# A change to a kernel

A Trainium2 kernel in raw Bass. Each change is traced through the code before it is run; then its result is given, and at the end why.

## The inputs

From the reference program:

~~~python
D_MODEL = 1024
BATCH = 1
SEQ = 256
DEPTH = 2
DEC_BATCH = 8
DEC_SEQ = 4
PAST_LEN = 2048
PAGE_SIZE = 128
MIX_WIDTH = D_MODEL
CONV_WIDTH = MIX_WIDTH // 2
CONV_K = 3
DN_HEADS = 4
DN_HEAD_DIM = (MIX_WIDTH - CONV_WIDTH) // DN_HEADS
DN_WIDTH = DN_HEADS * DN_HEAD_DIM
DN_CONV_K = 4
DN_CHUNK = 64
D_FF = 2816
N_EXPERTS = 8
TOP_K = 2
D_EXPERT = D_FF // 2
N_DENSE = (DEPTH + 1) // 2
N_MOE = DEPTH // 2
DEEPNORM_ALPHA = (2.0 * DEPTH) ** 0.25
DEEPNORM_BETA = (8.0 * DEPTH) ** -0.25
LN_EPS = 1e-5
RMS_EPS = 1e-6
OFF_CB = 0
OFF_CC = OFF_CB + CONV_WIDTH
OFF_CH = OFF_CC + CONV_WIDTH
OFF_QKV = OFF_CH + CONV_WIDTH
OFF_Z = OFF_QKV + 3 * DN_WIDTH
OFF_BETA = OFF_Z + DN_WIDTH
OFF_A = OFF_BETA + DN_HEADS
P_TOTAL = OFF_A + DN_HEADS
kernel_name = 'hymba_conv_gdn_deepnorm_adaln_step'
F32 = jnp.float32
_drawn_inputs = setup_inputs
def setup_inputs(seed: int = 0) -> dict:
    key = jax.random.key(seed)
    ks = jax.random.split(key, 32)
    nrm = jax.random.normal
    d = D_MODEL
    dt = jnp.exp(jax.random.uniform(ks[10], (DEPTH, DN_HEADS), F32, np.log(1e-3), np.log(1e-1)))
    return {
        'x_prompt': nrm(ks[0], (BATCH, SEQ, d), F32),
        'x_sample': nrm(ks[1], (DEC_BATCH, DEC_SEQ, d), F32),
        'state_conv': nrm(ks[2], (DEPTH, DEC_BATCH, CONV_K - 1, CONV_WIDTH), F32),
        'state_dn_conv': nrm(ks[3], (DEPTH, DEC_BATCH, DN_CONV_K - 1, 3 * DN_WIDTH), F32),
        'state_dn': 0.1 * nrm(ks[4], (DEPTH, DEC_BATCH, DN_HEADS, DN_HEAD_DIM, DN_HEAD_DIM), F32),
        'c_prompt': nrm(ks[5], (BATCH, d), F32),
        'c_sample': nrm(ks[6], (DEC_BATCH, d), F32),
        'w_in': nrm(ks[7], (DEPTH, d, P_TOTAL), F32) * d ** -0.5,
        'conv_w': nrm(ks[8], (DEPTH, CONV_K, CONV_WIDTH), F32) * CONV_K ** -0.5,
        'dn_conv_w': nrm(ks[9], (DEPTH, DN_CONV_K, 3 * DN_WIDTH), F32) * DN_CONV_K ** -0.5,
        'a_log': jnp.log(jax.random.uniform(ks[11], (DEPTH, DN_HEADS), F32, 1.0, 16.0)),
        'dt_bias': dt + jnp.log(-jnp.expm1(-dt)),
        'dn_norm_w': 1.0 + 0.02 * nrm(ks[12], (DEPTH, DN_HEAD_DIM), F32),
        'w_out': nrm(ks[13], (DEPTH, MIX_WIDTH, d), F32) * MIX_WIDTH ** -0.5 * DEEPNORM_BETA,
        'w_ada': nrm(ks[14], (DEPTH, d, 6 * d), F32) * d ** -0.5 * 0.2,
        'b_ada': 0.02 * nrm(ks[15], (DEPTH, 6 * d), F32),
        'ln_g': 1.0 + 0.02 * nrm(ks[16], (DEPTH, 2, d), F32),
        'ln_b': 0.02 * nrm(ks[17], (DEPTH, 2, d), F32),
        'w_ff_gate': nrm(ks[18], (N_DENSE, d, D_FF), F32) * d ** -0.5,
        'w_ff_up': nrm(ks[19], (N_DENSE, d, D_FF), F32) * d ** -0.5,
        'w_ff_down': nrm(ks[20], (N_DENSE, D_FF, d), F32) * D_FF ** -0.5 * DEEPNORM_BETA,
        'w_router': nrm(ks[21], (N_MOE, d, N_EXPERTS), F32) * d ** -0.5,
        'b_router': 0.01 * nrm(ks[22], (N_MOE, N_EXPERTS), F32),
        'w_exp_gate': nrm(ks[23], (N_MOE, N_EXPERTS, d, D_EXPERT), F32) * d ** -0.5,
        'w_exp_up': nrm(ks[24], (N_MOE, N_EXPERTS, d, D_EXPERT), F32) * d ** -0.5,
        'w_exp_down': nrm(ks[25], (N_MOE, N_EXPERTS, D_EXPERT, d), F32) * D_EXPERT ** -0.5 * DEEPNORM_BETA,
    }
def setup_inputs(seed=0):
    import zlib
    import numpy as np
    out = dict(_drawn_inputs(seed))
    spreads = {}
    factors = {'dn_norm_w': 7.359, 'b_router': 4.078}
    for name, (base, spread) in spreads.items():
        noise = np.random.default_rng([zlib.crc32(name.encode()), seed]).standard_normal(out[name].shape)
        drawn = base * np.exp(spread * noise) if base else spread * noise
        out[name] = jnp.asarray(drawn.astype(out[name].dtype))
    for name, factor in factors.items():
        out[name] = (out[name] * factor).astype(out[name].dtype)
    return out
~~~

## The kernel

This version passes the check below. Parts that the changes do not touch are left out, as marked.

~~~python
from contextlib import ExitStack
import concourse.bass as bass
from concourse import mybir
F32 = mybir.dt.float32
F32R = mybir.dt.float32r
ALU = mybir.AluOpType
ACT = mybir.ActivationFunctionType
AX_X = mybir.AxisListType.X
P = 128
D = 1024
KT = D // P
NP_ = 256
NSEQ = 8
NT = 4
NS = NSEQ * NT
N = NP_ + NS
DEPTH = 2
CW = 512
CT = CW // P
H = 4
QT = 3 * H
CK, DK = 3, 4
CE = NP_ + CK - 1 + NSEQ * (NT + CK - 1)
DE = NP_ + DK - 1 + NSEQ * (NT + DK - 1)
DS0 = NP_ + DK - 1
CS0 = NP_ + CK - 1
PTOT = 3592
FF = 2816
FT = FF // P
NE = 8
DX = FF // 2
XT = DX // P
QTR = KT // 2
ALPHA = (2.0 * DEPTH) ** 0.25
LN_EPS = 1e-5
RMS_EPS = 1e-6
NU = 9
DEC = 8
C1U = [1, 3, 5, 7, 8]
BLK = 2048
RAW = 6
SPLIT = 2
W_IN = [('k', 8), ('k', 9), ('q', 6), ('q', 7), ('v', 10), ('v', 11),
        ('z', 12), ('z', 13), ('c', 2), ('h', 4), ('c', 3), ('h', 5), ('b', 0), ('b', 1)]
ADA_CB = 6 * D // 512
LEVELS = [2, 4, 8, 16, 32, 64]
GRP = {'A': (2, 3, [0, 1, 2, 3]), 'B': (6, 7, [4, 5, 6, 7]), 'C': (2, 3, [8])}
XCB = -(-DX // 256)
XUP = 2 * XCB
XD_K = [6, XT - 6]
XDB = D // 256
XB = XUP + 2 * XDB
XRAW = 8
XSPLIT = 4
TT = 96
NTT = N // TT
DENSE = 2
CAPS = [min(N, 2 * N // (r + 1)) for r in range(NE)]
CAPS = [c + c % 2 for c in CAPS]
SLOTS = []
SLOT_OFF = {}
for _r in range(DENSE, NE):
    SLOT_OFF[_r] = sum(w_ for _, _, w_ in SLOTS)
    _parts = -(-CAPS[_r] // P)
    for _i in range(_parts):
        SLOTS.append((_r, SLOT_OFF[_r] + _i * (CAPS[_r] // _parts), CAPS[_r] // _parts))
NSLOT = sum(w_ for _, _, w_ in SLOTS)
TILES = {r: [i for i, t in enumerate(SLOTS) if t[0] == r] for r in range(DENSE, NE)}
WMAX = max(CAPS[DENSE:])
UG_CUT = (0, 336, NSLOT)
CHUNK = [4, 4, 3]
DOWN = [(0, 0), (0, 1), (1, 0), (1, 1), (0, 2), (1, 2)]
SUP = 4 * len(CHUNK)
SB = SUP + len(DOWN)
def x_blocks():
    out = []
    for r in range(NE):
        if r < DENSE:
            for b in range(XB):
                if b < XUP:
                    out.append((r, b, KT, min(256, DX - b // 2 * 256)))
                else:
                    out.append((r, b, XD_K[b % 2], 256))
        else:
            for b in range(SB):
                if b < SUP:
                    out.append((r, b, 4, CHUNK[b // 4] * P))
                else:
                    out.append((r, b, CHUNK[DOWN[b - SUP][1]], 512))
    return out
def chunks_of(n_):
    return sum(len(TILES[DENSE + x // len(CHUNK)]) for x in range(n_))
def halves_of(n_):
    return sum(len(TILES[DENSE + x // 2]) for x in range(n_))
XG = x_blocks()
NX = len(XG)
XFIRST = [next(g for g, t in enumerate(XG) if t[0] == r) for r in range(NE)]
def steps_of():
    s = [('start',), ('params',)]
    early = [(0, c) for c in range(ADA_CB)] + [(1, c) for c in range(4)]
    late = [(1, c) for c in range(4, ADA_CB)]
    ada = list(early)
    last = []
    def more_ada(n=1):
        for _ in range(n):
            if ada:
                a = ada.pop(0)
                if last:
                    s.append(('adaT', *last.pop()))
                s.append(('ada', *a))
                last.append(a)
    def flush():
        if last:
            s.append(('adaT', *last.pop()))
    def tile(l, m, t):
        s.append(('pt', l, m, t))
    for l in range(DEPTH):
        if l == 0:
            more_ada(4)
            flush()
        else:
            assert not ada
            ada += late
        fill = [(m, t) for m in range(6, 14) for t in range(2)]
        def filler(n=1):
            for _ in range(n):
                tile(l, *fill.pop(0))
        def cv(g, h):
            s.append(('cv', l, g, h))
        def solve(k, lev):
            s.append((k, l, lev, 'A'))
            s.append((k, l, lev, 'B'))
            if lev == 2:
                s.append((k, l, lev, 'C'))
        def one(*names):
            for name in names:
                s.append((name, l))
        one('st_in')
        s.append(('u', l, 0))
        if l > 0:
            more_ada(2)
        one('st_cp', 'ba')
        tile(l, 0, 0)
        one('ba2')
        tile(l, 0, 1)
        cv('k', 0)
        one('gb')
        tile(l, 1, 0)
        cv('k', 1)
        one('gc')
        tile(l, 1, 1)
        cv('k', 2)
        one('gs')
        cv('k', 3)
        tile(l, 2, 0)
        s.append(('ss', l, 'k'))
        tile(l, 2, 1)
        s.append(('norm', l, 'k'))
        one('gx')
        cv('q', 0)
        tile(l, 3, 0)
        one('kk')
        cv('q', 1)
        more_ada()
        tile(l, 3, 1)
        cv('q', 2)
        one('tokk')
        cv('q', 3)
        one('mt')
        tile(l, 4, 0)
        one('tm')
        s.append(('ss', l, 'q'))
        tile(l, 4, 1)
        solve('X', 2)
        cv('v', 0)
        s.append(('norm', l, 'q'))
        tile(l, 5, 0)
        solve('Y', 2)
        cv('v', 1)
        tile(l, 5, 1)
        solve('X', 4)
        one('gi')
        more_ada()
        solve('Y', 4)
        cv('v', 2)
        one('att', 'xs')
        cv('v', 3)
        filler()
        solve('X', 8)
        one('qd')
        filler()
        solve('Y', 8)
        s.append(('st_out', l, 0))
        if l == 0:
            more_ada()
        else:
            filler()
        solve('X', 16)
        s.append(('st_out', l, 1))
        filler()
        solve('Y', 16)
        s.append(('st_out', l, 2))
        one('sd_in')
        more_ada()
        solve('X', 32)
        one('v8')
        filler()
        solve('Y', 32)
        if l == 0:
            more_ada()
        else:
            filler()
        solve('X', 64)
        filler()
        solve('Y', 64)
        if l == 0:
            more_ada()
        filler()
        one('tokv')
        if l == 0:
            more_ada()
            filler(2)
        filler()
        one('wt')
        filler()
        one('c0')
        filler()
        one('c1')
        if l == 0:
            more_ada()
            filler()
        filler()
        one('c2')
        if l == 0:
            filler()
        filler()
        one('on')
        s.append(('su', l, 0))
        filler()
        one('og')
        s.append(('su', l, 1))
        filler(len(fill))
        one('cs_out')
        for m in range(4):
            for t in range(2):
                s.append(('wo', l, m, t))
            if m == 0:
                one('sd_out')
            if m == 1 or (l == 0 and m == 2):
                more_ada()
        s.append(('lnm', l, 0))
        more_ada()
        s.append(('lnv', l, 0))
        more_ada(1 if l == 0 else 99)
        flush()
        s.append(('u', l, 1))
        s.append(('ffn', l) if l % 2 == 0 else ('moe', l))
        s += [('lnm', l, 1), ('lnv', l, 1)]
    assert not ada and not last
    s.append(('out',))
    return s
STEPS = steps_of()
OUT_BANKS = (0, 1, 2, 3, 6, 7)
def banks_of(step):
    k = step[0]
    one = lambda *b: {x: 1 for x in b}
    if k == 'start':
        return one(*range(8))
    if k == 'params':
        return one(0, 1, 2)
    if k == 'ada':
        return one(4)
    if k == 'adaT':
        return one(5)
    if k in ('ba', 'ba2'):
        return one(7)
    if k == 'st_in':
        return one(6)
    if k in ('pt', 'wo'):
        return one(step[3])
    if k in ('ss', 'gc', 'on'):
        return one(2, 3, 6, 7)
    if k == 'st_out':
        return one(5)
    if k == 'cs_out':
        return one(6)
    if k == 'tokk':
        return one(2, 3, 6)
    if k == 'tokv':
        return one(7, 2, 3)
    if k == 'att':
        return one(6, 7, 2)
    if k == 'kk':
        return one(3, 6, 7)
    if k == 'mt':
        return one(2, 3, 6)
    if k == 'X':
        return one(GRP[step[3]][0])
    if k == 'Y':
        return one(*(GRP[step[3]][:2] if step[2] < 64 else GRP[step[3]][1:2]))
    if k == 'wt':
        return one(2, 3, 6)
    if k == 'c0':
        return one(7, 2, 3)
    if k == 'c1':
        return one(6, 3)
    if k == 'c2':
        return one(7, 2, 3)
    if k == 'su':
        return one(2, 3, 6, 7)
    if k == 'lnm':
        return one(6)
    if k == 'lnv':
        return one(7)
    if k == 'out':
        return one(*OUT_BANKS)
    return {}
def positions():
    n = m = a = 0
    out = []
    for s in STEPS:
        out.append((n, m, a))
        if s[0] == 'ada':
            n, a = n + 2, a + 2
        elif s[0] in ('pt', 'wo') and s[3] == 0:
            n = n + 1
        elif s[0] == 'ffn':
            n, m = n + FFN_BLOCKS, m + FFN_BLOCKS
    return out
UP_CB = FF // 256
UP_ROUNDS = UP_CB // 3
DOWN_K = [8, 8, 6]
FFN_BLOCKS = 2 * UP_CB + 12
POS = positions()
W_SLOT = {_s[:3]: _p[0] % RAW for _s, _p in zip(STEPS, POS) if _s[0] in ('pt', 'wo') and _s[3] == 0}
W_TURN = {_s[:3]: _p[0] // RAW for _s, _p in zip(STEPS, POS) if _s[0] in ('pt', 'wo') and _s[3] == 0}
SPLITS = []
for _s, (_n, _m, _a) in zip(STEPS, POS):
    if _s[0] == 'ffn':
        SPLITS += [(_n + _b, BLK) for _b in range(2 * UP_CB)]
        SPLITS += [(_n + 2 * UP_CB + _b, DOWN_K[_b % 3] * 256) for _b in range(12)]
F0 = next(p[1] for t, p in zip(STEPS, POS) if t[0] == 'ffn')
BY_DVE = [F0 <= x < F0 + FFN_BLOCKS for x in range(len(SPLITS))]
def lo_of(m):
    return ("lo_made_dve" if BY_DVE[m] else "lo_made"), BY_DVE[:m + 1].count(BY_DVE[m])
LOADS = []
_f = [0] * 8
for _s, (_n, _m, _a) in zip(STEPS, POS):
    if _s[0] == 'ada':
        LOADS += [('ada', _a), ('ada', _a + 1)]
    elif _s[0] in ('pt', 'wo') and _s[3] == 0:
        LOADS.append(('tile', _f[1] + 1))
    elif _s[0] == 'ffn':
        LOADS += [('lo', _m + _b) for _b in range(FFN_BLOCKS)]
    for _b, _k in banks_of(_s).items():
        _f[_b] += _k
def slot_freed(slot):
    kind, v = LOADS[max(x for x in range(len(LOADS)) if x % RAW == slot)]
    if kind == 'lo':
        return lo_of(v)
    return ("bank_full1", v) if kind == 'tile' else ("ada_used", v + 1)
M_END = FFN_BLOCKS
def rep(ap, at, n):
    a = ap.unsqueeze(at)
    shape = list(a.shape)
    shape[at] = n
    return a.broadcast_to(shape)
def program(nc, ins, outs, steps=None):
    steps = STEPS if steps is None else steps
    with ExitStack() as ctx:
        def sb(name, shape, dt=F32):
            return ctx.enter_context(nc.sbuf_tensor(name, shape, dt))
        sems = {}
        def S(name):
            if name not in sems:
                sems[name] = ctx.enter_context(nc.semaphore(name))
            return sems[name]
        bank = [ctx.enter_context(nc.psum_tensor(f"bank{i}", [P, 512], F32)) for i in range(8)]
        full = [S(f"bank_full{i}") for i in range(8)]
        read = [S(f"bank_read{i}") for i in range(8)]
        raw = sb("raw", [P, RAW, BLK])
        raw_at = nc.sbuf_base - 4 * RAW * BLK
        hi = [sb(f"hi{i}", [P, BLK], F32R) for i in range(SPLIT)]
        hi_at = nc.sbuf_base - 4 * SPLIT * BLK
        lo = [sb(f"lo{i}", [P, BLK], F32R) for i in range(SPLIT)]
        lo_at = nc.sbuf_base - 4 * SPLIT * BLK
        xT = sb("xT", [P, KT, N])
        UH = sb("UH", [P, KT, N], F32R)
        uh_at = nc.sbuf_base - 4 * KT * N
        um_at = nc.sbuf_base
        UL = sb("UL", [P, KT, N], F32R)
        UM = nc.alloc_sbuf_tensor_at("UM", [P, KT, N], F32, offset=um_at)
        ul_at = nc.sbuf_base - 4 * KT * N
        mod = sb("mod", [P, 2, 6 * KT, 1 + NSEQ])
        pT = sb("pT", [P, 3, P])
        ident = sb("ident", [P, P])
        ones = sb("ones", [P, P])
        tri = sb("tri", [P, P])
        eps = sb("eps", [P, 3])
        mask_at = (nc.sbuf_base + 63) // 64 * 64
        tri4 = sb("tri4", [P, P])
        blk4 = sb("blk4", [P, P])
        lows = sb("lows", [P, P])
        lows4 = sb("lows4", [P, P])
        lev = {s: sb(f"lev{s}", [P, P]) for s in [1] + LEVELS}
        lev1T = sb("lev1T", [P, P])
        sel = sb("sel", [P, 1 + NSEQ])
        mask8 = sb("mask8", [P, NSEQ])
        hm = sb("hm", [P, H])
        cT = sb("cT", [P, KT, 32])
        par = sb("par", [P, 2, 2, NU])
        wba = sb("wba", [P, 2, KT, 32])
        small = sb("small", [P, 256])
        adas = sb("adas", [P, 512])
        pb = sb("pb", [P, N + P])
        KV8 = sb("KV8", [P, 2, P])
        CSC = sb("CSC", [P, CT, 2 * (1 + NSEQ)])
        splits = sum(FFN_BLOCKS for x in steps if x[0] == 'ffn')
        base = nc.sbuf_base
        base = (base + 63) // 64 * 64
        limit = nc.sbuf_usable_end
        def at(name, off, shape, dt=F32):
            n = 1
            for x in shape[1:]:
                n *= x
            assert base + 4 * (off + n) <= limit, (name, base + 4 * (off + n) - limit)
            return nc.alloc_sbuf_tensor_at(name, shape, dt, offset=base + 4 * off)
        U = P * NU
        o = 0
        EXT_O = o; o += 4096
        QKV_O = o; o += QT * N
        CH_O = o; o += CT * CE
        Z_O = o; o += H * N
        T_O = o; o += U
        TT_O = o; o += U
        ATT_O = o; o += U
        KD_O = o; o += U
        VB_O = o; o += U
        R_O = o; o += 5 * P
        WT_O = o; o += 4 * P
        WQ_O = o; o += 2 * P
        QD_O = o; o += 4 * P
        SP_O = o; o += 4 * P
        CB_O = o; o += (4 * DE + 7) // 8 * 8
        EG_O = o; o += 5 * P
        CT_O = o; o += 2 * KT
        EXT = at("EXT", EXT_O, [P, QT, DE])
        SD = at("SD", EXT_O, [P, NSEQ, H, P])
        QKV = at("QKV", QKV_O, [P, QT, N])
        M = nc.alloc_sbuf_tensor_at("M", [P, NU, P], F32, offset=uh_at)
        MT = nc.alloc_sbuf_tensor_at("MT", [P, NU, P], F32, offset=uh_at + 4 * U)
        V = at("V", QKV_O + 2 * U, [P, NU, P])
        OT = at("OT", QKV_O, [P, H, N])
        RBO = at("RBO", QKV_O + U, [P, H, N])
        CH = at("CH", CH_O, [P, CT, CE])
        Z = at("Z", Z_O, [P, H, N])
        Tm = at("Tm", T_O, [P, NU, P])
        GS = nc.alloc_sbuf_tensor_at("GS", [P, NU, P], F32, offset=lo_at)
        TTm = at("TTm", TT_O, [P, NU, P])
        GI = nc.alloc_sbuf_tensor_at("GI", [P, NU, P], F32, offset=lo_at + 4 * BLK)
        U32 = at("U32", T_O, [P, KT, N])
        NST = nc.alloc_sbuf_tensor_at("NST", [3 * 9, QT * P], F32, offset=hi_at + 4 * BLK)
        NSC = at("NSC", T_O, [2 * 9, CT * P])
        ATT = at("ATT", ATT_O, [P, NU, P])
        RB = at("RB", ATT_O, [P, H, N])
        SIN = nc.alloc_sbuf_tensor_at("SIN", [3 * NSEQ, QT * P + CW], F32, offset=hi_at + 4 * BLK)
        SQQ = nc.alloc_sbuf_tensor_at("SQQ", [P, H, N], F32, offset=hi_at + 4 * BLK)
        KD = at("KD", KD_O, [P, NU, P])
        SQ = at("SQ", KD_O, [P, H, N])
        VB = at("VB", VB_O, [P, NU, P])
        GU = at("GU", VB_O, [P, NU, P])
        VX = at("VX", VB_O, [P, NSEQ, P])
        R = at("R", R_O, [P, 5, P])
        WT = at("WT", WT_O, [P, H, P])
        WQ = at("WQ", WQ_O, [P, 2, P])
        QD = at("QD", QD_O, [P, H, P])
        SP = at("SP", SP_O, [P, H, P])
        CB = at("CB", CB_O, [P, 4, DE])
        WM = nc.alloc_sbuf_tensor_at("WM", [P, H, NSEQ, 36], F32, offset=lo_at)
        QM = nc.alloc_sbuf_tensor_at("QM", [P, H, NSEQ, 36], F32, offset=lo_at + 4 * BLK)
        X = nc.alloc_sbuf_tensor_at("X", [P, NU, P], F32, offset=hi_at)
        SQO = at("SQO", CB_O, [P, H, N])
        EG = at("EG", EG_O, [P, 5, P])
        CTM = nc.alloc_sbuf_tensor_at("CTM", [P, 2, N], F32, offset=hi_at + 4 * U)
        YTM = nc.alloc_sbuf_tensor_at("YTM", [P, CE], F32, offset=hi_at + 4 * (U + 2 * N))
        XAM = at("XAM", CT_O, [P, 2, KT])
        CST = at("CST", WT_O, [P, QT, 27])
        XIN = at("XIN", 0, [P, 3, D])
        PIN = at("PIN", 3 * D, [P, 3, P])
        CIN = at("CIN", 3 * D + 3 * P, [1 + NSEQ, D])
        CSI = at("CSI", 3 * D + 3 * P + D, [1 + NSEQ, D])
        ROW = at("ROW", 3 * D + 3 * P + 2 * D, [1, 16])
        PBR = at("PBR", 3 * D + 3 * P + 2 * D + 16, [P, 2, 2, H])
        PTM = at("PTM", 3 * D + 3 * P + 2 * D + 32, [P, 4, H])
        XSQ = at("XSQ", TT_O, [P, KT, N])
        LNM = at("LNM", TT_O + KT * N, [P, N])
        LNR = at("LNR", TT_O + KT * N + N, [P, N])
        WTM = at("WTM", TT_O + KT * N + 2 * N, [P, 2, NS])
        UAB = at("UAB", TT_O + KT * N + 2 * N + 2 * NS, [P, 2, KT, 1 + NSEQ])
        XAB = at("XAB", TT_O + KT * N + 2 * N + 2 * NS + 2 * KT * (1 + NSEQ), [P, 2, KT])
        HH = at("HH", 0, [P, FT, N], F32R)
        HL = at("HL", FT * N, [P, FT, N], F32R)
        SG = at("SG", 2 * FT * N, [P, 2, N])
        HF = at("HF", 2 * FT * N + 2 * N, [P, 2, N])
        WR = at("WR", QD_O, [P, KT, NE])
        BR = at("BR", QD_O + KT * NE, [1, NE])
        WTM2 = at("WTM2", 2 * FT * N + 4 * N, [P, 2, NS])
        def at_m(name, off, shape, dt=F32):
            n = 1
            for x in shape[1:]:
                n *= x
            assert mask_at + 4 * (off + n) <= limit, (name, mask_at + 4 * (off + n) - limit)
            return nc.alloc_sbuf_tensor_at(name, shape, dt, offset=mask_at + 4 * off)
# ... lines 514 to 521 left out
        XHH = at_m("XHH", o, [P, XT, N], F32R); o += XT * N
        XHL = at_m("XHL", o, [P, XT, N], F32R); o += XT * N
        UTH = at_m("UTH", 0, [TT, NTT, D], F32R)
        UTL = at_m("UTL", NTT * D, [TT, NTT, D], F32R)
        SGX = at_m("SGX", 0, [P, 2, 512])
        HFX = at_m("HFX", 1024, [P, 2, 512])
        YSH = at_m("YSH", 2048, [P, 2, D], F32R)
        YSL = at_m("YSL", 4096, [P, 2, D], F32R)
        XSG = at_m("XSG", o, [P, 2, N]); o += 2 * N
        XHF = at_m("XHF", o, [P, 2, N]); o += 2 * N
        GB = at_m("GB", o, [P, N]); o += N
# ... lines 533 to 535 left out
        ST = at_m("ST", o, [P, len(SLOTS), N], F32R); o += len(SLOTS) * N
        UG = at_m("UG", o, [P, KT, NSLOT]); o += KT * NSLOT
        OH = at_m("OH", o, [TT, NTT, NSLOT], F32R)
        DG = at_m("DG", o + (NTT * NSLOT + 7) // 8 * 8, [TT, DENSE, NTT, TT])
        UGH = at_m("UGH", o, [P, KT, WMAX], F32R)
        UGL = at_m("UGL", o + KT * WMAX, [P, KT, WMAX], F32R); o += 2 * KT * WMAX
        YTM2 = at_m("YTM2", o, [P, 2, NS]); o += 2 * NS
        HHX = nc.alloc_sbuf_tensor_at("HHX", [P, XT, WMAX], F32R, offset=uh_at)
        HLX = nc.alloc_sbuf_tensor_at("HLX", [P, XT, WMAX], F32R, offset=ul_at)
        LG = at_m("LG", o, [NE, N]); o += N
        IOTA = at_m("IOTA", o, [TT, WMAX]); o += WMAX
        IDX = at_m("IDX", o, [P, NE]); o += NE
        PR = at_m("PR", o, [TT, NTT, NE]); o += NTT * NE
        EQ = at_m("EQ", o, [TT, NTT, NE]); o += NTT * NE
        SEL = at_m("SEL", o, [TT, NTT, NE]); o += NTT * NE
        SE2 = at_m("SE2", o, [TT, NTT, NE]); o += NTT * NE
        POSM = at_m("POSM", o, [TT, NTT, NE]); o += NTT * NE
        POSR = at_m("POSR", o, [TT, NTT, NE]); o += NTT * NE
        GATR = at_m("GATR", o, [TT, NTT, NE]); o += NTT * NE
        PP = at_m("PP", o, [TT, NTT, NE, NE]); o += NTT * NE * NE
        RNK = at_m("RNK", o, [TT, NE, NE]); o += NE * NE
        RNX = at_m("RNX", o, [TT, NE, NE]); o += NE * NE
        KEY = at_m("KEY", o, [TT, NE]); o += NE
        NLE = at_m("NLE", o, [TT, NE]); o += NE
        RED = at_m("RED", o, [TT, 8]); o += 8
        EID = at_m("EID", o, [TT, NE], mybir.dt.int32); o += NE
        GSL = at_m("GSL", o, [P, len(SLOTS)]); o += len(SLOTS)
        YO = at("YO", 0, [P, 3, D])
        block = ctx.enter_context(nc.Block())
        def x_raw(g):
            return raw_x[g % XRAW][:, 0:XG[g][2] * XG[g][3]]
        def x_lo(dve, g):
            dve.wait_ge(S("x_hi_made"), g + 1)
            dve.tensor_tensor(lo_x[g % XRAW][:, 0:XG[g][2] * XG[g][3]], x_raw(g),
                              hi_x[g % XSPLIT][:, 0:XG[g][2] * XG[g][3]].bitcast(F32),
                              ALU.subtract).then_inc(S("x_lo_made"), 1)
        def walk(fn):
            fills = [0] * 8
            for i, s in enumerate(steps):
                fn(s, i, list(fills))
                for b, n in banks_of(s).items():
                    fills[b] += n
        def w_src(s):
            l, m = s[1], s[2]
            if s[0] == 'pt':
                c = W_IN[m][1] * 256
                return ins['w_in'][l, :, c:c + 256].rearrange("(k p) n -> p k n", p=P)
            return ins['w_out'][l, :, m * 256:m * 256 + 256].rearrange("(k p) n -> p k n", p=P)
        @block.sync
        def _(sp):
            owner = []
            def freed_by(kind):
                k, v = kind
                if k == 'lo':
                    return lo_of(v)
                return ("bank_full1", v) if k == 'tile' else ("ada_used", v + 1)
            def load(dst_cols, src, kind):
                n = len(owner)
                if n >= RAW:
                    name, v = freed_by(owner[n - RAW])
                    sp.wait_ge(S(name), v)
                sp.dma_start(dst_cols, src).then_inc(S(f"raw_full{n % RAW}"), 16)
                owner.append(kind)
            def step(s, i, base):
                n, m, a = POS[i]
                k = s[0]
                l = s[1] if len(s) > 1 else 0
                if k == 'start':
                    for c in range(3):
# ... lines 605 to 640 left out
                    def up_src(w, j):
                        return w[:, bass.ds(j * 256, 256)].rearrange("(k p) n -> p k n", p=P)
                    def dst(n, kk):
                        return raw[:, n % RAW, 0:kk * 256].rearrange("p (k n) -> p k n", k=kk)
# ... lines 645 to 699 left out
            def then(ins_):
                count[0] += 1
                ins_.then_inc(S("pool_step"), 1)
                pool.wait_ge(S("pool_step"), count[0])
            def keep(t, pattern, base_, cm, op=ALU.is_ge, fill=0.0):
                then(pool.affine_select(out=t, in_=t, compare_op=op, fill=fill, base=base_,
                                        pattern=pattern, channel_multiplier=cm))
# ... lines 707 to 751 left out
        def _(pe):
            def fill(base, b, nth=1):
                if base[b] + nth - 1 > 0:
                    pe.wait_ge(read[b], base[b] + nth - 1)
            def mm3(out, wh, wl, xh, xl, start, stop):
                pe.matmul(out, wh, xh, start=start, stop=False)
                pe.matmul(out, wl, xh, start=False, stop=False)
                return pe.matmul(out, wh, xl, start=False, stop=stop)
            def tiles(base, b, t, m, kt, xh, xl, start=True, stop=True, nth=1, last=True):
                s_ = m % SPLIT
                wh = hi[s_][:, 0:kt * 256].rearrange("p (k n) -> p k n", k=kt)
                wl = lo[s_][:, 0:kt * 256].rearrange("p (k n) -> p k n", k=kt)
                for k in range(kt):
                    mm = mm3(bank[b][:, 0:N], wh[:, k, t * P:t * P + P], wl[:, k, t * P:t * P + P],
                             xh[:, k, :], xl[:, k, :], start and k == 0, stop and k == kt - 1)
                return mm
            def x_tiles(b, t, g, xh, xl, start=True, stop=True):
                _, _, kk, w_ = XG[g]
                wh = hi_x[g % XSPLIT][:, 0:kk * w_].rearrange("p (k n) -> p k n", k=kk)
                wl = lo_x[g % XRAW][:, 0:kk * w_].rearrange("p (k n) -> p k n", k=kk)
                for k in range(kk):
                    mm = mm3(bank[b][:, 0:N], wh[:, k, t * P:t * P + P], wl[:, k, t * P:t * P + P],
                             xh[:, k, :], xl[:, k, :], start and k == 0, stop and k == kk - 1)
                return mm
            def slot_tiles(out, g, xh, xl, start, stop):
                _, _, kk, w_ = XG[g]
                wh = hi_x[g % XSPLIT][:, 0:kk * w_].rearrange("p (k n) -> p k n", k=kk)
                wl = lo_x[g % XRAW][:, 0:kk * w_].rearrange("p (k n) -> p k n", k=kk)
                for k in range(kk):
                    pe.matmul(out, xh[:, k, :], wh[:, k, :], start=start and k == 0, stop=False)
                    pe.matmul(out, xh[:, k, :], wl[:, k, :], start=False, stop=False)
                    mm = pe.matmul(out, xl[:, k, :], wh[:, k, :], start=False, stop=stop and k == kk - 1)
                return mm
            def mean_part(d):
                return pe.matmul(bank[6][:, 0:N], ones[:, :], xT[:, d, :], start=(d == 0), stop=(d == KT - 1))
            def sum_rows(src, b):
                return pe.matmul(bank[b][:, 0:N], ones[:, :], src, start=True, stop=True)
            def step(s, i, base):
                n, m, a = POS[i]
                k = s[0]
                l = s[1] if len(s) > 1 else 0
                if k == 'start':
                    pe.wait_ge(S("ident_made"), 1)
# ... lines 795 to 865 left out
                    def part(t, ds):
                        for d in ds:
                            if k == 'pt':
                                x_ = UM[:, d, :]
                            else:
                                x_ = CH[:, d, 0:N] if d < CT else OT[:, d - CT, :]
                            mm = pe.matmul(bank[t][:, 0:N], w_[:, d, t * P:t * P + P], x_, start=(d == 0), stop=(d == KT - 1))
                        return mm
# ... lines 874 to 1008 left out
                elif k == 'c2':
# ... lines 1010 to 1022 left out
                    pe.matmul(bank[3][:, 0:P], WQ[:, 1, :], ident[:, :], start=False, stop=True).then_inc(full[3], 1)
                elif k == 'su':
                    q = s[2]
                    pe.wait_ge(S("vx_made"), l + 1)
                    for b in (2, 3, 6, 7):
                        fill(base, b)
                    for h, b in enumerate((2, 3, 6, 7)):
                        pe.matmul(bank[b][:, :], KD[32 * h:32 * h + 32, DEC, :],
                                  VX[32 * h:32 * h + 32, 4 * q:4 * q + 4, :], start=True, stop=True).then_inc(full[b], 1)
                elif k == 'on':
                    pe.wait_ge(S("o_squared"), l + 1)
                    for h, b in enumerate((2, 3, 6, 7)):
                        fill(base, b)
                        sum_rows(SQO[:, h, :], b).then_inc(full[b], 1)
                elif k == 'cs_out':
                    pe.wait_ge(S("cs_taken"), l + 1)
                    fill(base, 6)
# ... lines 1040 to 1075 left out
                    def up_block(r, b, first):
                        name, v = lo_of(m + b)
                        pe.wait_ge(S(name), r * 6 + v)
                        pair = b % 2
                        c = b // 2
                        if not (first and c == 0):
                            pe.wait_ge(S("ffn_gate_read") if pair == 0 else S("ffn_up_read"), r * 3 + c)
                        for t in range(2):
                            mm = tiles(None, 2 * pair + t, t, m + b, KT, UH, UL)
                        mm.then_inc(S("ffn_mm"), 1)
# ... lines 1086 to 1110 left out
                elif k == 'moe':
# ... lines 1112 to 1163 left out
                    def slot_masks(i):
                        r, off, w_ = SLOTS[i]
                        if i >= 2:
                            pe.wait_ge(S("st_read"), i - 1)
                        for c in range(NTT):
                            pe.transpose(bank[6 + i % 2][0:w_, c * TT:c * TT + TT],
                                         OH[:, c, off:off + w_].bitcast(F32), ident[0:TT, 0:TT])
                        for c in range(NTT):
                            mm = pe.matmul(bank[6 + i % 2][0:w_, N:N + 1], OH[:, c, off:off + w_].bitcast(F32),
                                           GATR[:, c, r:r + 1], start=(c == 0), stop=(c == NTT - 1))
                        mm.then_inc(S("st_full"), 1)
                    for g in range(XFIRST[DENSE]):
# ... lines 1176 to 1190 left out
                        else:
# ... lines 1192 to 1195 left out
                            if r == 0 and b == XUP:
                                pe.wait_ge(S("st_read"), len(SLOTS))
                            if b % 2 == 0 and (cb > 1 or r > 0):
                                pe.wait_ge(S("y_scaled"), r * XDB + (cb - 1))
# ... lines 1200 to 1202 left out
                        mm.then_inc(S("x_mm"), 1)
                        if r == 0 and 1 <= b <= len(SLOTS):
                            slot_masks(b - 1)
                    def turn_h(r, ci):
# ... lines 1207 to 1222 left out
                    def scatter(r, pair, banks):
                        for x, b in enumerate(banks):
                            d = 2 * pair + x
                            for t, i in enumerate(TILES[r]):
                                w_ = SLOTS[i][2]
                                pe.matmul(bank[b][:, 0:N], YSH[0:w_, t, d * P:d * P + P], ST[0:w_, i, :],
                                          start=(t == 0), stop=False)
                                mm = pe.matmul(bank[b][:, 0:N], YSL[0:w_, t, d * P:d * P + P], ST[0:w_, i, :],
                                               start=False, stop=(t == len(TILES[r]) - 1))
                        mm.then_inc(S("sc_full"), 1)
                    for g in range(XFIRST[DENSE], NX):
# ... lines 1234 to 1291 left out
        def _(act):
            def got(base, b, nth=1):
                act.wait_ge(full[b], base[b] + nth)
            stores = {}
            def store(dst, src, name):
                stores[name] = stores.get(name, 0) + 16
                act.dma_start(dst, src).then_inc(S(name), 16)
            def hi_part(m):
                n, cols = SPLITS[m]
                act.wait_ge(S(f"raw_full{n % RAW}"), 16 * (n // RAW + 1))
                act.activation(hi[m % SPLIT][:, 0:cols], raw[:, n % RAW, 0:cols], ACT.Copy).then_inc(S("hi_made"), 1)
            def x_hi(g):
                q = g % XSPLIT
                act.wait_ge(S(f"x_full{g % XRAW}"), 16 * (g // XRAW + 1))
                if g >= XSPLIT:
                    act.wait_ge(S("x_mm"), g - XSPLIT + 1)
                act.activation(hi_x[q][:, 0:XG[g][2] * XG[g][3]], x_raw(g), ACT.Copy).then_inc(S("x_hi_made"), 1)
            def past_in(l):
                act.dma_start(SIN[0:24, 0:QT * P], ins['state_dn_conv'][l].rearrange("s k c -> (s k) c")).then_inc(S("past_loaded"), 16)
                act.dma_start(SIN[0:16, QT * P:], ins['state_conv'][l].rearrange("s k c -> (s k) c")).then_inc(S("past_loaded"), 16)
            def scale_x(ab):
                for d in range(KT):
                    op = act.activation(xT[:, d, :], xT[:, d, :], ACT.Identity, bias=ab[:, 1, d:d + 1],
                                        scale=ab[:, 0, d:d + 1])
                op.then_inc(S("x_scaled"), 1)
            def rsqrt(dst, src_banks, base, scale, eps_col, name):
                for i_, b in enumerate(src_banks):
                    got(base, b)
                    act.activation(dst[:, i_, :] if dst.shape[1] != N else dst[:, :], bank[b][:, 0:N], ACT.Ln,
                                   bias=eps[:, eps_col:eps_col + 1], scale=scale).then_inc(read[b], 1)
                act.wait_ge(read[src_banks[-1]], base[src_banks[-1]] + 1)
                act.activation(dst[:, :, :] if dst.shape[1] != N else dst[:, :],
                               dst[:, :, :] if dst.shape[1] != N else dst[:, :], ACT.Exp, scale=-0.5).then_inc(S(name), 1)
            def step(s, i, base):
                n, m, a = POS[i]
                k = s[0]
                l = s[1] if len(s) > 1 else 0
                if k == 'start':
                    act.wait_ge(S("c_loaded"), 32)
# ... lines 1331 to 1444 left out
                elif k == 'c2':
# ... lines 1446 to 1449 left out
                    act.activation(SQO[:, :, :], OT[:, :, :], ACT.Square).then_inc(S("o_squared"), 1)
                elif k == 'on':
                    rsqrt(RBO, (2, 3, 6, 7), base, 1.0 / P, 1, "o_norm")
                elif k == 'sd_out':
                    act.wait_ge(S("s2_made"), l + 1)
                    store(outs[4][l, 0].rearrange("h k v -> k h v"), SP[:, :, :], "sp_stored")
                    act.wait_ge(S("sd_made"), l + 1)
                    store(outs[7][l].rearrange("s h k v -> k s h v"), SD[:, :, :, :], "sd_stored")
                elif k == 'cs_out':
                    got(base, 6)
                    act.copy(NSC[:, :], bank[6][0:18, :]).then_inc(read[6], 1)
# ... lines 1461 to 1505 left out
                elif k == 'moe':
# ... lines 1507 to 1510 left out
                    def ut_hi(x):
                        act.wait_ge(S("ut_full"), x + 1)
                        act.copy(UTH[:, x // 2, x % 2 * 512:x % 2 * 512 + 512], bank[x][0:TT, :]).then_inc(S("uth_made"), 1)
# ... lines 1514 to 1527 left out
                    for g in range(XFIRST[DENSE]):
# ... lines 1529 to 1540 left out
                        elif b < XUP:
                            act.wait_ge(S("xhf_made"), r * XCB + (j + 1))
                            act.activation(XHH[:, 2 * j:2 * j + n_t, :], XHF[:, 0:n_t, :], ACT.Copy).then_inc(S("xhh_made"), 1)
                        if r == 0 and 1 <= b <= len(SLOTS):
                            i = b - 1
                            n_ = SLOTS[i][2]
# ... lines 1547 to 1600 left out
        def _(dve):
            count = [0]
            def then(ins_):
                count[0] += 1
                ins_.then_inc(S("dve_step"), 1)
                dve.wait_ge(S("dve_step"), count[0])
            def got(base, b, nth=1):
                dve.wait_ge(full[b], base[b] + nth)
            def halves(row, width):
                s0 = NP_ + width
                return row[:, width:s0], row[:, s0:].rearrange("p (s t) -> p s t", s=NSEQ)[:, :, width:]
            def add_scaled(src, d, l, g, tmp):
                gate = mod[:, l, g * KT + d, :]
                dve.scalar_tensor_tensor(xT[:, d, 0:NP_], src[:, 0:NP_], gate[:, 0:1], xT[:, d, 0:NP_],
                                         ALU.mult, ALU.add)
                then(dve.tensor_tensor(tmp.rearrange("p (s t) -> p s t", s=NSEQ),
                                       src[:, NP_:N].rearrange("p (s t) -> p s t", s=NSEQ),
                                       rep(gate[:, 1:], 2, NT), ALU.mult))
                return dve.tensor_tensor(xT[:, d, NP_:N], tmp, xT[:, d, NP_:N], ALU.add)
            def low(n, m, r, b):
                s_ = (m + b) % SPLIT
                cols = BLK if b < 2 * UP_CB else DOWN_K[(b - 2 * UP_CB) % 3] * 256
                dve.wait_ge(S("hi_made"), r * 6 + (m + b + 1))
                dve.tensor_tensor(lo[s_][:, 0:cols], raw[:, (n + b) % RAW, 0:cols],
                                  hi[s_][:, 0:cols].bitcast(F32), ALU.subtract).then_inc(S("lo_made_dve"), 1)
            dve.wait_ge(S("ident_made"), 1)
            def step(s, i, base):
                n, m, a = POS[i]
                k = s[0]
                l = s[1] if len(s) > 1 else 0
                w = lambda j, n_=NU: small[:, j:j + n_]
                if k == 'start':
# ... lines 1633 to 1659 left out
                elif k == 'u':
# ... lines 1661 to 1672 left out
                    U = UM if s[2] == 0 else U32
# ... lines 1674 to 1718 left out
                elif k in ('pt', 'wo'):
# ... lines 1720 to 1731 left out
                    else:
# ... lines 1733 to 1749 left out
                        elif what == 'b':
                            j = blk_ * 2 + t
                            wk = lambda q: pT[:, 1, 96 + (l * CK + q) * CT + j:97 + (l * CK + q) * CT + j]
                            W_ = CE - CK + 1
# ... lines 1754 to 1765 left out
                elif k == 'cv':
# ... lines 1767 to 1772 left out
                    W_ = DE - DK + 1
# ... lines 1774 to 1867 left out
                elif k == 'X':
                    b, _, us = GRP[s[3]]
                    n_ = len(us)
                    got(base, b)
                    dve.tensor_tensor(X[:, us[0]:us[0] + n_, :], bank[b][:, 0:n_ * P].rearrange("p (u t) -> p u t", t=P),
                                      rep(lev[s[2]][:, :], 1, n_), ALU.mult).then_inc(read[b], 1)
                    dve.wait_ge(read[b], base[b] + 1)
                elif k == 'Y':
                    b, bt, us = GRP[s[3]]
                    n_ = len(us)
                    for t_, bb in ((Tm, b), (TTm, bt)):
                        if t_ is Tm and s[2] == 64:
# ... lines 1880 to 1903 left out
                elif k == 'c2':
# ... lines 1905 to 1914 left out
                    dve.nop().then_inc(S("s2_made"), 1)
                elif k == 'su':
                    q = s[2]
                    s4 = slice(4 * q, 4 * q + 4)
# ... lines 1919 to 2033 left out
                    def ut_lo(x):
                        dve.wait_ge(S("uth_made"), x + 1)
                        v = slice(x % 2 * 512, x % 2 * 512 + 512)
                        dve.tensor_tensor(UTL[:, x // 2, v], bank[x][0:TT, :], UTH[:, x // 2, v].bitcast(F32),
                                          ALU.subtract).then_inc(S("utl_made"), 1)
# ... lines 2039 to 2112 left out
                    def add_slots(n_, pair, banks):
                        dve.wait_ge(S("sc_full"), n_ + 1)
                        for x, b in enumerate(banks):
                            op = add_scaled(bank[b], 2 * pair + x, l, 5, YTM2[:, x, :])
                        op.then_inc(S("sc_read"), 1)
# ... lines 2118 to 2164 left out
_INS = ['x_prompt', 'x_sample', 'state_conv', 'state_dn_conv', 'state_dn', 'c_prompt', 'c_sample',
        'w_in', 'conv_w', 'dn_conv_w', 'a_log', 'dt_bias', 'dn_norm_w', 'w_out', 'w_ada', 'b_ada', 'ln_g', 'ln_b',
        'w_ff_gate', 'w_ff_up', 'w_ff_down', 'w_router', 'b_router', 'w_exp_gate', 'w_exp_up', 'w_exp_down']
_OUTS = [(1, NP_, D), (NSEQ, NT, D), (DEPTH, 1, CK - 1, CW), (DEPTH, 1, DK - 1, QT * P), (DEPTH, 1, H, P, P),
         (DEPTH, NSEQ, CK - 1, CW), (DEPTH, NSEQ, DK - 1, QT * P), (DEPTH, NSEQ, H, P, P)]
def kernel(**inputs):
# ... lines 2171 to 2176 left out
    for name in _INS:
        a = _np.ascontiguousarray(inputs[name])
        arrays[f"in_{name}_dram"] = a
        ins[name] = nc.dram_tensor(f"in_{name}_dram", a.shape, _mybir.dt.from_np(a.dtype), kind="ExternalInput").ap()
    for i, shape in enumerate(_OUTS):
        outs.append(nc.dram_tensor(f"out_{i}_dram", shape, _mybir.dt.float32, kind="ExternalOutput").ap())
    program(nc, ins, outs)
    r = _run(nc, [arrays], core_ids=[0])
    return tuple(r.results[0][f"out_{i}_dram"] for i in range(len(_OUTS)))
~~~

## The check

Each version is built for the chip and then run in the instruction-level simulator with its race detector on. The run must end, and the outputs must be finite and agree with the reference within bounds. A version can fail by a data race, a semaphore race, a deadlock, NaN or inf, wrong values, a read of memory that it has not written, or a refusal by the build. The simulator fills memory that was never written with NaN and refuses most reads of bytes that still belong to an earlier tile. The race detector takes semaphore waits and drains, with what follows from them, as order. Queue order serves between TensorE's matmuls and transposes, except in the row-tile case below; on another engine it does not order a compute instruction's write after an earlier compute instruction's read, whatever the distance. It also counts as data races, when nothing orders them, two engines on one PSUM bank and 32-partition quadrant, reads included; two matmuls from different row tiles of one tiling mode into one bank and quadrant; and two Pool instructions in which different Q7 cores both read or both write the same 16 partitions, the cores being counted from each operand's start partition. A wait on an engine's compute instruction covers its earlier compute instructions. Most reads of SBUF or PSUM bytes last written under another tensor's name are refused, padding included.

## Change 1, to the kernel above

~~~diff
--- before.py
+++ after.py
@@ -233,21 +233,22 @@
         one('c2')
         if l == 0:
             filler()
-        filler()
-        one('on')
-        s.append(('su', l, 0))
+        filler(len(fill) - 1)
+        one('cs_out', 'on')
         filler()
         one('og')
-        s.append(('su', l, 1))
-        filler(len(fill))
-        one('cs_out')
+        s.append(('su', l, 0))
         for m in range(4):
             for t in range(2):
                 s.append(('wo', l, m, t))
             if m == 0:
+                s.append(('su', l, 1))
+            if m == 0:
                 one('sd_out')
             if m == 1 or (l == 0 and m == 2):
                 more_ada()
+            if m == 2:
+                one('sd_out')
         s.append(('lnm', l, 0))
         more_ada()
         s.append(('lnv', l, 0))
~~~

### Trace

1. Hunk list, one hunk in `steps_of`.
- `filler(); on; su 0` becomes `filler(len(fill) - 1); cs_out, on`. It moves projection tiles and `cs_out` (bank 6, NSC at T_O) before `on` (banks 2, 3, 6, 7).
- `og`, then `su 1; filler(len(fill)); cs_out` becomes `og`, `su 0` (banks 2, 3, 6, 7; KD, VX, SD).
- In the `wo` loop, `su 1` is added at m == 0, before the retained `sd_out`.
- A second `one('sd_out')` is added at m == 2. It touches SP, SD, `outs[4]`, `outs[7]`, `sp_stored`, `sd_stored`.

2. Does `fill` still empty exactly? Layer 0 pops 1 after `att`/`xs`, then after `qd`, `st_out 1`, `v8`, `X 64`, `Y 64` (6 so far), 2+1 after `tokv`, 1 after `wt`, 1 after `c0`, 2 after `c1`, 1 after `c2`: 14 of 16. `filler(1)` and `filler()` take (13,0) and (13,1). Layer 1 has popped 12 before the end of `c2`, so `filler(3)` and `filler()` take the last four. Each count reaches 16, and `POS`, `LOADS` and the bank counts are derived from the new list.

3. Can `cs_out` precede tile (13,1)? PE does `pe.wait_ge(S("cs_taken"), l + 1)` ahead of that tile. The `'b'` branch convolves CH, and `wo` later reads `CH[:, d, 0:N]`; the state must be taken from the c·h product, complete at m = 11. The line that increments `cs_taken` is left out. Were it in the last 'b' tile, PE would hang here; nothing printed says so.

4. NSC lies over Tm (T_O). Act writes it after `got(base, 6)`, and the PE matmuls of that fill follow every earlier PE step of `wt`, `c0`, `c1`, `c2`. A wait on a TensorE instruction covers its earlier ones, so PE's old reads of Tm are ordered before `act.copy(NSC...)`.

5. Does `su 1` inside `wo` meet a bank conflict? `wo` uses `one(step[3])`, banks 0 and 1, and from m == 1 on also bank 6, through `mean_part`. `su` uses 2, 3, 6, 7 with `fill(base, b)` for each. At m == 0 the sets are disjoint, `wo` at m == 1 does `fill(base, 6)` before it writes bank 6, and `lnm` on bank 6 comes later with its own count.

6. Does `su 1` still find KD unit 8? `wo` on DVE may write WTM at TT_O + 2304 + 576 = KD_O + 576, 64 words, ending at 640. UAB and XAB end at KD_O + 800. KD[:, DEC] is words 1024 to 1151. VX sits in VB_O, beyond these. No overlap arises, so the later `su 1` reads intact operands.

7. Is the first `sd_out` satisfiable? It stands after both `su` steps, so `s2_made` (from `c2`) and `sd_made` can reach l + 1 from earlier positions on DVE. The increment of `sd_made` is in the omitted `su` body. No new wait cycle is visible.

8. What does the second `sd_out` do? For l = 0 the list near the end is wo(0,·), su 1, sd_out, wo(1,·), ada, wo(2,·), ada, sd_out, wo(3,·). Act runs `act.wait_ge(S("s2_made"), 1)`, already true, then `store(outs[4][0, 0]..., SP, "sp_stored")` again, then `sd_made >= 1`, already true, and `store(outs[7][0]..., SD, "sd_stored")` again. Both pairs write identical DRAM ranges: 4·128·128 floats for SP and 8·4·128·128 floats for SD.

9. Does anything order the second store after the first? `store` only counts and issues: `act.dma_start(dst, src).then_inc(S(name), 16)`. The branch waits on neither `sp_stored` nor `sd_stored`. The intervening `wo` and `ada` steps concern banks 0, 1, 4, 5, 6 and weights; their printed parts wait on no store. The Trainium skill's DMA page says two DMAs through the same engine or queue are not ordered, with only the completion semaphore giving order. So two writes to `outs[7][0]` are unordered. The equal values do not remove the write-write conflict.

10. Semaphore side: `sd_stored` now rises 32 per layer. HH occupies words 0 to 6335 over SD's 0 to 4095, so the FFN must wait for the SD store somewhere; that wait is left out. If it expects 16 for layer 0, the two DMAs in flight can jointly fill it, which the same skill page warns about. That would be a semaphore race, and it comes after the DRAM conflict in layer 0. The `stores` dictionary keeps any final wait built on it at the right total.

11. Weighing: the duplicate DRAM write is met first, in layer 0 at m == 2, and follows from printed lines on every schedule lacking an unseen wait between. The shared count on `sd_stored` ranks second, and a hang on `cs_taken` third, since its increment is unseen. The forecast is a data race on `outs[4]` and `outs[7]`.

Verdict before the run: it fails with a data race (chance of passing: 7 in 100).

### Result

The version failed with a data race.

~~~text
RaceCondition: Single-core race (core 0)
WRITE(out_4_dram) without proper synchronization with prior op WRITE(out_4_dram) that updates sp_stored to 16, but this WRITE only waited on sp_stored >= 0. Both are SDMA packets (numbered per (queue, engine) ring, over the whole run, in the order their producers registered them): prior is packets on HWDGE queue of Activation (qActDynamicHW) engines 0,1,2,3,4,5,6,7,8,9,10,11,12,13,14,15 (#7 on engine 0); current is packets on HWDGE queue of Activation (qActDynamicHW) engines 0,1,2,3,4,5,6,7,8,9,10,11,12,13,14,15 (#9 on engine 0): same ring (engine 0), but no packet from #7 up to (not including [cut]
Prior Instruction I-9524 : ACT DMACopy wait:S[s2_made]>=1 out=[dt.float32@out_4_dram_set:[[128, 128], [16384, 4], [1, 128]]] in=[dt.float32@SP_80_set:[[512, 128], [128, 4], [1, 128]]] queue=qActDynamicHW mode=Copy oob_is_err=True cce_op=AluOpType.bypass single_packet=False ant_dge_precooked=True  update:S[sp_stored]+=16
Current Instruction I-9534 : ACT DMACopy wait:S[s2_made]>=1 out=[dt.float32@out_4_dram_set:[[128, 128], [16384, 4], [1, 128]]] in=[dt.float32@SP_80_set:[[512, 128], [128, 4], [1, 128]]] queue=qActDynamicHW mode=Copy oob_is_err=True cce_op=AluOpType.bypass single_packet=False ant_dge_precooked=True  update:S[sp_stored]+=16
~~~

## Trying a fix

Steps 8 and 9 found this fault: I-9524 and I-9534 are the two layer-0 stores of SP to out_4_dram, and I-9534 waited only on sp_stored >= 0. One `sd_out` per layer must remain; dropping the m == 0 one keeps the change's later placement.

~~~diff
--- before.py
+++ after.py
@@ -244,6 +244,4 @@
             if m == 0:
                 s.append(('su', l, 1))
-            if m == 0:
-                one('sd_out')
             if m == 1 or (l == 0 and m == 2):
                 more_ada()
~~~

Each layer again issues one store of SP and one of SD, so no second write to `outs[4]` or `outs[7]` exists and both counts rise by 16 per layer. At m == 2 the store still follows both `su` steps. The remaining risk lies in left-out code: a reuse of SP or SD, or a reader in layer 1, that the moved steps expose. The failing run got past `cs_out` in layer 0, which makes a hang there unlikely. Chance of passing: 82 in 100.

The patched version passed the check.

The pass, obtained in the simulator and not on a chip, confirms the cause. The patch cures the fault, because each layer now stores SP and SD once, and it adds no wait. It gives up only the earlier call at `m == 0`, while the moved `cs_out` and `su` steps stay. No other printed place needs mending. The moved steps passed together, so no run tests one of them alone.

## Why change 1 failed

The rule that decides the case is in the Trainium skill (DMA: Bandwidth & Descriptors): sharing a queue or ring does not order a later write after an earlier write, and a wait on the first DMA's full completion count does. Before the change `steps_of` placed `sd_out` once per layer, so `store` needed no such wait.

On a chip the reported pair does no visible damage by the printed code: both stores have the same source, destination and access pattern. No printed step between them rewrites SP, so either landing order leaves the same bytes. Whether a later wait on `sp_stored` or `sd_stored` would release SP or SD while the duplicate store still reads them depends on omitted lines; not run.

The trace in hindsight. The forecast was right. Steps 8 and 9 decided it and hold. The run reported the `outs[4]` pair; the `outs[7]` pair has the same form and is likely a race too, but it was not reported.

The pass of the patched version settles the doubts in steps 2 to 6 as far as the simulator goes. It keeps `cs_out` ahead of tile (13, 1) and keeps `su 1` at `m == 0`, so the hang considered in step 3 does not occur.

Step 10 rested on left-out waits. Its suspected second fault, 32 per layer on `sd_stored`, was not tested: the patched version adds 16 per layer.

To carry over. When a change moves a step in a schedule list, count how often that step now occurs per layer. If a DMA store occurs twice on one destination, look for a wait on the first store's full completion count, since the shared queue gives no order.
